# A change to a kernel

A Trainium2 kernel in raw Bass for eight cores. Each change is traced through the code before it is run; then its result is given, and at the end why.

## The inputs

From the reference program:

~~~python
D_MODEL = 1024
BATCH = 16
SEQ = 256
DEPTH = 2
DEC_BATCH = 2
DEC_SEQ = 1024
GRID_W = 64
N_RET_HEADS = 4
RET_DK = 128
RET_DV = 256
RET_CHUNK = 128
N_GMLP_GROUPS = 4
GMLP_CH = 128
GMLP_CHUNK = 128
RET_QK_W = N_RET_HEADS * RET_DK
RET_V_W = N_RET_HEADS * RET_DV
GMLP_W = N_GMLP_GROUPS * GMLP_CH
EVEN_IN_W = 2 * RET_QK_W + 2 * RET_V_W + 2 * GMLP_W
EVEN_OUT_W = RET_V_W + GMLP_W
CONV_CH = D_MODEL
CONV_K = 3
D_FF = 4 * D_MODEL
N_MOD = 6
EPS = 1e-6
def setup_inputs(seed: int = 0) -> dict:
    key = jax.random.key(seed)
    ks = jax.random.split(key, 32)
    nrm = lambda k, shape, s: jax.random.normal(k, shape, jnp.float32) * s
    d = D_MODEL
    inp = {}
    inp["x_prompt"] = nrm(ks[0], (BATCH, SEQ, d), 1.0)
    inp["x_sample"] = nrm(ks[1], (DEC_BATCH, DEC_SEQ, d), 1.0)
    inp["state_l0_ret"] = nrm(ks[2], (DEC_BATCH, 2, N_RET_HEADS, RET_DK, RET_DV), 0.5)
    inp["c"] = nrm(ks[3], (DEC_BATCH, d), 1.0)
    inp["c_ctx"] = nrm(ks[4], (d,), 1.0)
    inp["l0_norm1"] = 1.0 + nrm(ks[5], (d,), 0.1)
    inp["l0_w_in"] = nrm(ks[6], (d, EVEN_IN_W), d ** -0.5)
    inp["l0_ret_decay_exp"] = (5.0 + jnp.arange(N_RET_HEADS, dtype=jnp.float32))[None, :] + nrm(ks[7], (2, N_RET_HEADS), 0.1)
    inp["l0_gmlp_ws"] = nrm(ks[8], (N_GMLP_GROUPS, GMLP_CHUNK, GMLP_CHUNK), GMLP_CHUNK ** -0.5)
    inp["l0_gmlp_b"] = 1.0 + nrm(ks[9], (N_GMLP_GROUPS, GMLP_CHUNK), 0.1)
    inp["l0_w_out"] = nrm(ks[10], (EVEN_OUT_W, d), EVEN_OUT_W ** -0.5)
    inp["l0_norm2"] = 1.0 + nrm(ks[11], (d,), 0.1)
    inp["l0_w_mod"] = nrm(ks[12], (d, N_MOD * d), 0.5 * d ** -0.5)
    inp["l0_b_mod"] = nrm(ks[13], (N_MOD * d,), 0.02)
    inp["l0_ffn_w1"] = nrm(ks[14], (d, D_FF), d ** -0.5)
    inp["l0_ffn_w2"] = nrm(ks[15], (D_FF, d), D_FF ** -0.5)
    inp["l1_norm1"] = 1.0 + nrm(ks[16], (d,), 0.1)
    inp["l1_w_in"] = nrm(ks[17], (d, 3 * CONV_CH), d ** -0.5)
    inp["l1_conv_w"] = nrm(ks[18], (CONV_K, CONV_CH), CONV_K ** -0.5)
    inp["l1_w_out"] = nrm(ks[19], (CONV_CH, d), CONV_CH ** -0.5)
    inp["l1_norm2"] = 1.0 + nrm(ks[20], (d,), 0.1)
    inp["l1_w_mod"] = nrm(ks[21], (d, N_MOD * d), 0.5 * d ** -0.5)
    inp["l1_b_mod"] = nrm(ks[22], (N_MOD * d,), 0.02)
    inp["l1_ffn_w1"] = nrm(ks[23], (d, D_FF), d ** -0.5)
    inp["l1_ffn_w2"] = nrm(ks[24], (D_FF, d), D_FF ** -0.5)
    inp["final_norm"] = 1.0 + nrm(ks[25], (d,), 0.1)
    return inp
~~~

## The kernel

This version passes the check below. Parts that the changes do not touch are left out, as marked.

~~~python
import numpy as np
import concourse.bass as bass
import concourse.mybir as mybir
from concourse.bass_utils import run_bass_kernel_spmd
F32 = mybir.dt.float32
BF16 = mybir.dt.bfloat16
AF = mybir.ActivationFunctionType
OP = mybir.AluOpType
D = 1024
NT = 768
HW = 784
EPS = 1e-6
# ... lines 13 to 16 left out
GRPS = [(0, 512, 0), (512, 768, 1)]
SEGS = [(2, 256), (4, 64)]
# ... lines 19 to 25 left out
    def up(self, *key, by=1):
        self.n += by
        self.counts[(self.name,) + key] = self.n
        return self.h, by
    def at(self, *key):
        return self.h, self.counts.get((self.name,) + key, 1)
# ... lines 32 to 51 left out
def weight_stream():
# ... lines 53 to 59 left out
    for l in (0, 1):
        if l == 1:
            placed = 0
            for m in range(8):
                while placed < (3 * m + 2) // 4 + 1:
                    s.append(("in1", 1, placed))
                    placed += 1
                if m in MODS_IN1:
                    s.append(("mod",) + MODS_IN1[m])
            s += [("out1", 1, b) for b in range(2)]
        for b in range(8):
            s.append(("w1", l, b))
            if b in MODS_W1[l]:
                s.append(("mod",) + MODS_W1[l][b])
        for m in range(8):
            s.append(("w2", l, m))
            if l == 0 and m in MODS_W2:
                s.append(("mod",) + MODS_W2[m])
# ... lines 78 to 80 left out
    for key in BEHIND:
# ... lines 82 to 84 left out
def _build(nc, counts):
    def din(name, shape):
        return nc.dram_tensor(name, list(shape), F32, kind="ExternalInput").ap()
    xin = din("xin", [128, 8, NT])
# ... lines 89 to 107 left out
    W[("out1", 1)] = din("l1_w_out", [2, 128, 4096])
    y_out = nc.dram_tensor("y", [D, NT], F32, kind="ExternalOutput").ap()
    ns_out = nc.dram_tensor("ns", [2, 2, 4, 128, 256], F32, kind="ExternalOutput").ap()
    pos = {"at": (nc.sbuf_base + 63) // 64 * 64}
    def sb(name, shape, dt=F32):
        size = 4 if dt == F32 else 2
        for n in shape[1:]:
            size *= n
        t = nc.alloc_sbuf_tensor_at(name, list(shape), dt, offset=pos["at"])
        pos["at"] += (size + 31) // 32 * 32
        assert pos["at"] <= 229368, (name, pos["at"])
        return t
    xT = sb("xT", [128, 8, NT])
    hT = sb("hT", [128, 8, HW], BF16)
    ring = [sb(f"ring{i}", [128, 4096], BF16) for i in range(NSLOT)]
    ident = sb("ident", [128, 128])
    ones_bf = sb("ones_bf", [128, 128], BF16)
    vecAT = sb("vecAT", [128, 96])
    vecBT = sb("vecBT", [128, 80])
# ... lines 127 to 139 left out
    nsq = sb("nsq", [128, 2, NT], BF16)
    rstd = sb("rstd", [128, NT])
    wbias = [sb(f"wbias{i}", [128, 32, 2]) for i in range(3)]
    at_tq = pos["at"]
    tq = [sb(f"tq{i}", [128, NT]) for i in range(3)]
# ... lines 145 to 158 left out
    qT = sb("qT", [128, 4, NT], BF16)
    at_k = pos["at"]
    kT = sb("kT", [128, 4, NT], BF16)
# ... lines 162 to 165 left out
    uT = sb("uT", [128, 4, NT])
    zone = pos["at"]
    pos["at"] = at_u
    gmT = sb("gmT", [128, 4, 2 * NT], BF16)
    pos["at"] = at_k
    xr = sb("xr", [128, 8, NT])
# ... lines 172 to 188 left out
    onorm = sb("onorm", [128, 8, NT], BF16)
    pos["at"] = at_o
    zg = sb("zg", [128, 6, 512])
    sqR = sb("sqR", [128, 2, 2, 256], BF16)
    pos["at"] = zone + 32768
    Sfp = sb("Sfp", [128, 3, 2, 256])
    pos["at"] = base
    mixT = sb("mixT", [128, 8, NT], BF16)
    pos["at"] = at_qd
    gtmp = sb("gtmp", [128, 2, NT])
# ... lines 199 to 205 stand in the diff
    scB = sb("scB", [128, 2, D], BF16)
    prod = sb("prod", [128, 2, D], BF16)
    identb = sb("identb", [128, 128], BF16)
    macc = sb("macc", [128, 2, 4, 2])
    pos["at"] = base
    mix1T = sb("mix1T", [128, 8, NT], BF16)
    PS = [nc.alloc_psum_tensor(f"ps{i}", [128, 512], F32) for i in range(8)]
    mm = Sig(nc, "matmuls_done", counts)
    ac = Sig(nc, "activations_done", counts)
    ve = Sig(nc, "vector_done", counts)
    po = Sig(nc, "power_done", counts)
    slot = [Sig(nc, f"slot{i}_filled", counts) for i in range(NSLOT)]
    ld = {n: Sig(nc, f"{n}_loaded", counts) for n in
          ("ident", "vA", "vB", "tri", "qrow", "rde", "cols", "gws", "gb", "s0", "xo0", "xo1", "xo2") + tuple(f"x{k}" for k in range(8))}
# ... lines 220 to 225 left out
    for i, key in enumerate(stream):
# ... lines 227 to 241 left out
    def sp_program(sp):
        for k in range(0, 8, 2):
            sp.dma_start(out=xT[:, k:k + 2, :], in_=xin[:, k:k + 2, :]).then_inc(*ld[f"x{k}"].up(0, by=16))
        sp.dma_start(out=vecBT[:, :], in_=vecB[:, :]).then_inc(*ld["vB"].up(0, by=16))
# ... lines 246 to 250 left out
        sp.dma_start(out=ident[:, :], in_=ident_d[:, :]).then_inc(*ld["ident"].up(0, by=16))
# ... lines 252 to 261 left out
        for gi, (a, b_, c) in enumerate(GRPS):
# ... lines 263 to 268 left out
    def pool_program(pool):
# ... lines 270 to 286 left out
        for t in range(6):
# ... lines 288 to 291 left out
            pool.tensor_tensor(bst[:, r, 11:12], bst[:, r, 10:11], mhalf[:, 0:1], OP.pow).then_inc(*po.up("z_rstd", t))
        for i in range(15, NP):
            load(i)
    def pe_program(pe):
        readers = {b: [] for b in range(8)}
        def claim(b):
            for s in readers[b]:
                pe.wait_ge(*s)
            readers[b] = []
        def group(out, pairs):
            n = len(pairs)
            for i, (l, r) in enumerate(pairs):
                inst = pe.matmul(out, l, r, start=(i == 0), stop=(i == n - 1))
            return inst
        def transposes(items):
            for o, i_, n in items:
                inst = pe.transpose(o, i_, ident[0:n, 0:n])
            return inst
        def stats(n, k):
# ... lines 311 to 313 left out
            if k == first:
                claim(6)
                claim(7)
# ... lines 317 to 322 left out
        def modulation(l, which, half, b):
            key = ("mod", l, which, half)
            pe.wait_ge(*piece_ready(key))
            claim(b)
            w = piece(key)
            for j in range(4):
                inst = group(PS[b][:, 2 * j:2 * j + 2], [(w[:, k, j * 128:(j + 1) * 128], scT[:, k, :]) for k in range(8)])
            inst.then_inc(*mm.up("piece", key))
# ... lines 331 to 350 left out
        for half in range(2):
# ... lines 352 to 361 left out
            for k in range(4 * half, 4 * half + 4):
                pe.wait_ge(*ac.at("h", 0, k))
                pe.wait_ge(*ve.at("h", 0, k))
                for m in range(4):
                    wt = w[:, k, m * 128:(m + 1) * 128]
                    inst = pe.matmul(PS[4 + m // 2][:, m % 2 * 256:m % 2 * 256 + 256], wt, hT[:, k, 512:768], start=(k == 0 and m % 2 == 0),
                                     stop=(k == 7), skip_group_check=True)
                    if k == 7:
                        inst.then_inc(*mm.up("q", m, 1))
                    inst = pe.matmul(PS[m][:, :], wt, hT[:, k, 0:512], start=(k == 0), stop=(k == 7))
                    if k == 7:
                        inst.then_inc(*mm.up("q", m, 0))
# ... lines 374 to 377 left out
        def turned(m):
            b = 6 + m % 2
            claim(b)
            if m == 0:
                pe.wait_ge(*ld["ident"].at(0))
            pe.wait_ge(*ac.at("kf", m))
            for t in range(4):
                inst = pe.transpose(PS[b][:, t * 128:(t + 1) * 128], kf[:, m % 2, t * 128:(t + 1) * 128], ident[:, :])
            inst.then_inc(*mm.up("kt", m))
# ... lines 387 to 419 left out
        def other_kv(t):
# ... lines 421 to 429 left out
            for hv in range(2):
                if t == 0:
                    pe.wait_ge(*piece_ready(("in0", 0, IN0[f"v{hv}"])))
# ... lines 433 to 435 left out
        def other_states(t):
# ... lines 437 to 442 left out
            for h in range(4):
                pe.matmul(PS[4 + h][:, 0:256], kso[:, r, 0, h * 128:(h + 1) * 128], vo[:, r, h * 256:(h + 1) * 256],
                          start=(t == 0), stop=(t == 5), skip_group_check=True)
                inst = pe.matmul(PS[4 + h][:, 256:512], kso[:, r, 1, h * 128:(h + 1) * 128], vo[:, r, h * 256:(h + 1) * 256],
                                 start=False, stop=(t == 5), skip_group_check=True)
                if t == 5:
                    inst.then_inc(*mm.up("So", 5, h))
            if t < 5:
                inst.then_inc(*mm.up("So", t))
# ... lines 452 to 459 left out
        def v_group(i):
            t, hv = 2 * (i // 4) + i % 2, i // 2 % 2
# ... lines 462 to 464 left out
        def scores(j):
# ... lines 466 to 470 left out
            for jt in range(2):
                inst = pe.matmul(PS[4][:, jt * 256:(jt + 1) * 256], kT[:, h, s * 256 + jt * 128:s * 256 + (jt + 1) * 128],
                                 qT[:, h, s * 256:(s + 1) * 256], start=True, stop=True)
            inst.then_inc(*mm.up("scores", j))
            readers[4] = [ve.at("PT", j)]
        def out_T(j):
# ... lines 477 to 486 left out
            for et in range(2):
# ... lines 488 to 492 left out
                inst = group(PS[b][:, et * 256:(et + 1) * 256], terms)
            inst.then_inc(*mm.up("o", j))
            readers[b] = [ve.at("onorm", j)]
        def final_state(j):
# ... lines 497 to 499 left out
            for d in range(2):
                inst = group(PS[b][:, d * 256:(d + 1) * 256], [(ksc[:, 2 * s + jt, d, h * 128:(h + 1) * 128],
                                                                v_tok[:, 2 * s + jt, h * 256:(h + 1) * 256]) for jt in range(2)])
            inst.then_inc(*mm.up("S_final", j))
# ... lines 504 to 514 left out
        def spatial(t):
# ... lines 516 to 520 left out
            for g in range(4):
                inst = pe.matmul(PS[b][:, g * 128:(g + 1) * 128], zn[:, t, g * 128:(g + 1) * 128], wsT[:, g, :], start=True, stop=True)
            inst.then_inc(*mm.up("sv", t))
# ... lines 524 to 548 left out
        def g_unit(m, between=None):
# ... lines 550 to 553 left out
            for gi in (1, 0):
                a, b_, c = GRPS[gi]
                b = gbank[("g", m)][gi]
                claim(b)
# ... lines 558 to 578 left out
        def chunk(key, gi, w, m, rhs, width, ks, first, last):
            b = pbank[key] + gi
            if first:
                claim(b)
            for k in ks:
                inst = pe.matmul(PS[b][:, 0:width], w[:, k, m * 128:(m + 1) * 128], rhs(k), start=(first and k == ks[0]),
                                 stop=(last and k == ks[-1]))
            if last:
                inst.then_inc(*mm.up(*key, gi))
# ... lines 588 to 591 left out
        nA, nB = (lambda k: mix1T[:, k, 0:512]), (lambda k: mix1T[:, k, 512:768])
# ... lines 593 to 595 left out
        def mod_behind(table, at):
            if at in table and table[at][:2] not in MOD_ROWS:
                key = ("mod",) + table[at]
                modulation(*table[at], pbank[key])
        def conditions(c):
            b = pbank[("cond", c)]
            if c == 0:
                pe.wait_ge(*ve.at("identb"))
            for k in range(8):
                if k % 4 == 0:
                    claim(b + k // 4)
                inst = pe.matmul(PS[b + k // 4][:, k % 4 * 128:(k % 4 + 1) * 128], scT[:, k, c:c + 1].broadcast_to([128, 128]), identb[:, :],
                                 start=True, stop=True)
            inst.then_inc(*mm.up("cond_row", c))
            for h in range(2):
                readers[b + h] = [ve.at("cond_row", c)]
        def freed(key, *what):
            for gi in range(2):
                readers[pbank[key] + gi] = [s(gi) for s in what]
# ... lines 615 to 629 left out
        for mg in range(2):
# ... lines 631 to 633 left out
        for mg in range(2):
            chunk(("out0", mg), 1, w, mg, mB, 256, order[11:], False, True)
            chunk(("out0", mg), 0, w, mg, mA, 512, order[11:], False, True)
        for mg in range(8):
# ... lines 638 to 644 left out
            freed(key, lambda gi: ve.at("x", 1, mg, gi))
# ... lines 646 to 652 left out
        def mlp_up(l, n):
# ... lines 654 to 656 left out
            for m in range(32):
# ... lines 658 to 663 left out
                freed(key, lambda gi: ve.at("t", l, m, gi))
# ... lines 665 to 667 left out
        for mg in range(8):
# ... lines 669 to 674 left out
                chunk(key, 0, w, 0, aA, 512, list(range(28)), True, False)
                pe.wait_ge(*ac.at("a", 0, 31))
                chunk(key, 1, w, 0, aB, 256, list(range(28, 32)), False, True)
                chunk(key, 0, w, 0, aA, 512, list(range(28, 32)), False, True)
            else:
                chunk(key, 1, w, 0, aB, 256, list(range(32)), True, True)
                chunk(key, 0, w, 0, aA, 512, list(range(32)), True, True)
            freed(key, lambda gi: ve.at("x", 2, mg, gi))
            mm.mark("piece", key)
# ... lines 684 to 705 stand in the diff
        for m in range(8):
            for j, part in enumerate(("cg", "hv", "bg")):
                key = (part, m)
                u = 3 * m + j
                pk = ("in1", 1, u // 4)
                if u >= 2:
                    if u % 4 == 0:
                        pe.wait_ge(*piece_ready(pk))
                    from_h(key, piece(pk), u % 4, list(range(8)), True, True)
# ... lines 715 to 722 stand in the diff
        pe.wait_ge(*ve.at("mix1", 6, 0))
# ... lines 724 to 731 stand in the diff
            chunk(("out1", mg), 0, w, mg, nA, 512, [7], False, True)
        for mg in range(8):
            key = ("out1", mg)
            pk = ("out1", 1, mg // 4)
            if mg == 4:
                pe.wait_ge(*piece_ready(pk))
            if mg >= 2:
                chunk(key, 1, piece(pk), mg % 4, nB, 256, list(range(8)), True, True)
                chunk(key, 0, piece(pk), mg % 4, nA, 512, list(range(8)), True, True)
            freed(key, lambda gi: ve.at("x", 3, mg, gi))
# ... lines 742 to 746 left out
        def last_stats(gi, k):
            a, b_, c = GRPS[gi]
# ... lines 749 to 751 left out
            if k == 5:
                claim(b)
            pe.wait_ge(*(ve if k == 5 else ac).at("nsq", 4, k, gi))
            pe.matmul(PS[b][:, 0:b_ - a], ones_bf[:, :], nsq[:, k % 2, a:b_], start=(k == 5), stop=(k == 7)).then_inc(*mm.up("ss", 4, k, gi))
        def last_part(gi, mg, ks):
            pk = ("w2", 1, mg)
            b = (8 * gi + mg) % 6
            if ks[0] == 0:
                claim(b)
# ... lines 761 to 763 left out
            a, b_, c = GRPS[gi]
            for k in ks:
                inst = pe.matmul(PS[b][:, 0:b_ - a], w[:, k, :], aT[:, k, a:b_], start=(k == 0), stop=(k == 31))
            if ks[-1] == 31:
                inst.then_inc(*mm.up("w2", 1, mg, gi))
# ... lines 769 to 775 left out
        for gi in range(2):
            for mg in range(8):
# ... lines 778 to 781 left out
                elif gi == 1:
# ... lines 783 to 785 left out
    def act_program(act):
        act.wait_ge(*ld["vB"].at(0))
        for c in range(2):
            act.activation(scT[:, :, c], vecBT[:, 40 + 8 * c:48 + 8 * c], AF.Silu).then_inc(*ac.up("cond"))
# ... lines 790 to 798 left out
        def inv_rms(n, gi, *ss):
            a, b_, c = GRPS[gi]
            act.wait_ge(*mm.at("ss", n, 7, *ss))
            act.activation(rstd[:, a:b_], PS[6 + gi][:, 0:b_ - a], AF.Ln, scale=1.0 / D, bias=EPS).then_inc(*ac.up("ln", n, gi))
            act.wait_ge(*ac.at("ln", n, gi))
            act.activation(rstd[:, a:b_], rstd[:, a:b_], AF.Exp, scale=-0.5).then_inc(*ac.up("rstd", n, gi))
# ... lines 805 to 811 left out
        act.activation(lgB[:, :], rdeT[:, :], AF.Exp, scale=-float(np.log(2.0))).then_inc(*ac.up("g0"))
        act.wait_ge(*ac.at("g0"))
        act.activation(lgB[:, :], lgB[:, :], AF.Ln, scale=-1.0, bias=1.0).then_inc(*ac.up("lg"))
        act.wait_ge(*ac.at("lg"))
        for d in range(2):
            ds = slice(4 * d, 4 * d + 4)
            act.activation(c0B[:, ds], lgB[:, ds], AF.Exp, scale=colsT[:, 4 + d:5 + d]).then_inc(*ac.up("c0B"))
            for jt in range(2):
                act.activation(kd[:, jt, ds], lgB[:, ds], AF.Exp, scale=colsT[:, 2 * d + jt:2 * d + jt + 1]).then_inc(*ac.up("kd"))
            for t in range(6):
                act.activation(kdo[:, t, ds], lgB[:, ds], AF.Exp, scale=colsT[:, 6 + 2 * t + d:7 + 2 * t + d]).then_inc(*ac.up("kdo"))
        def h_out(half):
            act.wait_ge(*ve.at("Amod", 0, 0, half))
            act.wait_ge(*ve.at("mod", 0, 0, half))
            for k in range(4 * half, 4 * half + 4):
                act.wait_ge(*ve.at("xr", k))
                act.activation(hT[:, k, 0:512], xr[:, k, 0:512], AF.Identity, scale=Amod[:, 0, k, 0:1],
                               bias=mod[0][:, k, 0:1]).then_inc(*ac.up("h", 0, k))
        h_out(0)
        act.wait_ge(*ve.at("tri"))
        for h in range(4):
            if h > 0:
                act.wait_ge(*ve.at("mask", h - 1))
            for d in range(2):
                act.activation(dec[:, d, :], tp[:, d, :], AF.Exp, scale=lgB[:, 4 * d + h:4 * d + h + 1]).then_inc(*ac.up("decay", h, d))
        h_out(1)
        act.wait_ge(*ld["qrow"].at(0))
        for d in range(2):
            for h in range(4):
                act.activation(qdec[:, d, h, :], qrow[:, d, :], AF.Exp, scale=lgB[:, 4 * d + h:4 * d + h + 1]).then_inc(*ac.up("qdec"))
        for m in range(4):
            act.wait_ge(*mm.at("q", m, 0))
            act.activation(qT[:, m, 0:512], PS[m][:, :], AF.Copy).then_inc(*ac.up("qT", m))
        def k_out(m):
            b = 2 * (m % 3)
            act.wait_ge(*mm.at("k", m, 1))
            act.activation(kT[:, m, 512:768], PS[b + 1][:, 0:256], AF.Copy).then_inc(*ac.up("kTB", m))
# ... lines 849 to 854 left out
            act.activation(kf[:, m % 2, :], PS[b][:, :], AF.Copy).then_inc(*ac.up("kf", m))
        def k_turned(m):
            act.wait_ge(*mm.at("kt", m))
            src = PS[6 + m % 2][:, :].rearrange("p (s j n) -> p j s n", s=2, j=2)
            for jt in range(2):
                act.activation(ksc[:, :, 1, m * 128:(m + 1) * 128].rearrange("p (s j) n -> p j s n", j=2)[:, jt], src[:, jt], AF.Copy,
                               scale=kd[:, jt, 4 + m:5 + m]).then_inc(*ac.up("ksc", m))
# ... lines 862 to 866 left out
        def other_rms(b, bk):
# ... lines 868 to 871 left out
            act.activation(ro, PS[bk][:, 0:256], AF.Ln, scale=1.0 / D, bias=EPS).then_inc(*ac.up("oln", b))
            act.wait_ge(*ac.at("oln", b))
            act.activation(ro, ro, AF.Exp, scale=-0.5).then_inc(*ac.up("ors", b))
        def other_h(b):
# ... lines 876 to 878 left out
            for k in range(4):
                act.activation(hoN[:, b % 2, k, :], xo[:, b, k, :], AF.Identity, scale=Amod[:, 0, k, 1:2],
                               bias=mod[0][:, k, 1:2]).then_inc(*ac.up("ho", b))
        def u_out(m):
            act.wait_ge(*mm.at("u", m, 0))
            act.activation(uT[:, m, 0:512], PS[2 * ((m + 1) % 3)][:, :], AF.Copy).then_inc(*ac.up("u", m))
# ... lines 885 to 903 left out
        for t in range(6):
            for hv in range(2):
                act.wait_ge(*mm.at("vo", t, hv))
                if t >= 2 and hv == 0:
                    act.wait_ge(*mm.at("So", t - 2))
                if t == 0 and hv == 0:
                    act.wait_ge(*mm.at("kt", 3))
                act.activation(vo[:, t % 2, hv * 512:(hv + 1) * 512], PS[obank[("vo", t, hv)]][:, :], AF.Copy).then_inc(*ac.up("vo", t, hv))
# ... lines 912 to 925 left out
        def z_norm(t):
# ... lines 927 to 929 left out
            act.activation(zn[:, t, :], zg[:, t, :], AF.Identity, scale=bst[:, t, 11:12], bias=bst[:, t, 12:13]).then_inc(*ac.up("zn", t))
# ... lines 931 to 937 left out
        def v_out(t):
            act.wait_ge(*mm.at("v", t, 0))
            act.activation(v_tok[:, t, 0:512], PS[vbank[("v", 4 * (t // 2) + t % 2)]][:, :], AF.Copy).then_inc(*ac.up("v", t))
        def state_out(j):
# ... lines 942 to 946 left out
            act.activation(Sfp[:, j % 3, :, :], PS[vbank[("St", j)]][:, :].rearrange("p (d e) -> p d e", d=2), AF.Copy
# ... lines 948 to 954 left out
        def o_rms(j):
# ... lines 956 to 959 left out
            act.activation(ro, PS[7][:, j % 2 * 256:(j % 2 + 1) * 256], AF.Ln, scale=4.0 / 256.0, bias=4.0 * EPS).then_inc(*ac.up("rln", j))
            act.wait_ge(*ac.at("rln", j))
            act.activation(ro, ro, AF.Exp, scale=-0.5).then_inc(*ac.up("ror", j))
        for i in range(12):
            if i % 4 < 2:
                v_out(2 * (i // 4) + i % 4)
            if i in (2, 3):
                t = i - 2
                act.wait_ge(*mm.at("v", t, 1))
                act.activation(v_tok[:, t, 512:1024], PS[vbank[("v", i)]][:, :], AF.Copy).then_inc(*ac.up("v1", t))
# ... lines 970 to 979 left out
        def g_out(m):
            if m >= 2:
                act.wait_ge(*ve.at("mix", m - 2))
            for gi in (1, 0):
                a, b_, c = GRPS[gi]
                act.wait_ge(*mm.at("g", m, gi))
                act.activation(gtmp[:, m % 2, a:b_], PS[gbank[("g", m)][gi]][:, 0:b_ - a], AF.Tanh, scale=0.5).then_inc(*ac.up("tanh", m, gi))
# ... lines 987 to 989 left out
        def resid(n, l, ni):
            for mg in range(8):
# ... lines 992 to 997 left out
                for gi in (1, 0):
                    a, b_, c = GRPS[gi]
                    act.activation(hT[:, mg, a:b_], xT[:, mg, a:b_], AF.Copy, scale=Amod[:, l * 2 + ni, mg, c:c + 1]
# ... lines 1001 to 1005 left out
        def mlp_up(l):
            for m in range(32):
                for gi in (1, 0):
                    a, b_, c = GRPS[gi]
                    act.wait_ge(*ve.at("t", l, m, gi))
                    act.activation(rl[:, m % 2, a:b_], tq[m % 3][:, a:b_], AF.Relu, bias=wbias[2 * l][:, m, c:c + 1]
                                   ).then_inc(*ac.up("relu", l, m, gi))
                act.wait_ge(*ac.at("relu", l, m, 0))
                act.activation(aT[:, m, :], rl[:, m % 2, :], AF.Square).then_inc(*ac.up("a", l, m))
        resid(1, 0, 1)
        wait_phase(act, "gate", ve, mm)
        for j in (5, 6, 7):
# ... lines 1018 to 1031 stand in the diff
            a, b_, c = GRPS[gi]
            for mg in range(8):
                act.wait_ge(*ve.at("x", 4, mg, gi))
                if mg < 6:
                    if mg >= 2:
                        act.wait_ge(*ve.at("sqsum", 4, max(mg - 2, 1), gi))
                    act.activation(tq[mg % 2][:, a:b_], xT[:, mg, a:b_], AF.Square).then_inc(*ac.up("nsq", 4, mg, gi))
                else:
                    if mg == 7:
# ... lines 1041 to 1045 left out
    def dve_program(dve):
# ... lines 1047 to 1049 left out
        for d, sign in ((0, 1.0), (1, -1.0)):
            dve.tensor_scalar(tp[:, d, :], triT[:, :], sign, 0.0, OP.mult, OP.max).then_inc(*ve.up("tri"))
        dve.tensor_scalar(ip[:, 0, :], triT[:, :], 0.0, SDK, OP.is_ge, OP.mult).then_inc(*ve.up("ind"))
        dve.tensor_scalar(ip[:, 1, :], triT[:, :], 0.0, SDK, OP.is_le, OP.mult).then_inc(*ve.up("ind"))
        def modulation(l, which, half, b):
            j0 = which * 8 + half * 4
            dve.wait_ge(*mm.at("piece", ("mod", l, which, half)))
            for c in range(2):
                dve.tensor_tensor(mod[l][:, j0:j0 + 4, c], PS[b][:, 0:8].rearrange("p (j c) -> p j c", c=2)[:, :, c],
                                  vecAT[:, l * 48 + j0:l * 48 + j0 + 4], OP.add).then_inc(*ve.up("mod", l, which, half))
            scales(l, which, half)
        done = []
        def mod_rows(l, which, half, steps):
# ... lines 1063 to 1068 left out
            for i in steps:
# ... lines 1070 to 1072 left out
                elif done:
                    dve.wait_ge(*ve.at("mod_step", done[-1], 6 + i))
                dve.scalar_tensor_tensor(prod[:, c, :], w[:, j, :], 1.0, scB[:, c, :], OP.mult, OP.mult, accum_out=macc[:, r, j, c:c + 1]
                                         ).then_inc(*ve.up("mod_step", key, i))
            if steps[-1] == 7:
                done.append(key)
                ve.mark("piece", key)
                dve.wait_ge(*ve.at("piece", key))
                for c in range(2):
                    dve.tensor_tensor(mod[l][:, j0:j0 + 4, c], macc[:, r, :, c], vecAT[:, l * 48 + j0:l * 48 + j0 + 4], OP.add
                                      ).then_inc(*ve.up("mod", l, which, half))
                scales(l, which, half)
        def scales(l, which, half):
            j0 = which * 8 + half * 4
            if which in (1, 4):
                ni = 0 if which == 1 else 1
                dve.wait_ge(*ve.at("mod", l, which, half))
                for c in range(2):
                    dve.scalar_tensor_tensor(Amod[:, l * 2 + ni, 4 * half:4 * half + 4, c], mod[l][:, j0:j0 + 4, c], 1.0,
                                             vecBT[:, (l * 2 + ni) * 8 + 4 * half:(l * 2 + ni) * 8 + 4 * half + 4], OP.add, OP.mult
                                             ).then_inc(*ve.up("Amod", l, ni, half))
        def mod_behind(table, at):
            if at in table and table[at][:2] not in MOD_ROWS:
                modulation(*table[at], pbank[("mod",) + table[at]])
        def conditions(c):
            b = pbank[("cond", c)]
# ... lines 1099 to 1103 left out
        def x_rms(ks):
            for k in ks:
                dve.wait_ge(*ld[f"x{k // 2 * 2}"].at(0))
                dve.tensor_tensor(xr[:, k, :], xT[:, k, :], rstd[:, :], OP.mult).then_inc(*ve.up("xr", k))
        def h_out(half):
# ... lines 1109 to 1113 left out
            for k in range(4 * half, 4 * half + 4):
                dve.tensor_scalar(hT[:, k, 512:768], xr[:, k, 512:768], Amod[:, 0, k, 1:2], mod[0][:, k, 1:2], OP.mult, OP.add
                                  ).then_inc(*ve.up("h", 0, k))
        for gi in range(2):
# ... lines 1118 to 1122 left out
        dve.tensor_scalar(kdo[:, :, :], kdo[:, :, :], SDK, None, OP.mult).then_inc(*ve.up("kdo"))
        dve.tensor_scalar(kd[:, :, :], kd[:, :, :], SDK, None, OP.mult).then_inc(*ve.up("kd"))
        dve.wait_ge(*ve.at("ind"))
        for h in range(4):
            dve.wait_ge(*ac.at("decay", h, 1))
            dve.tensor_tensor(dec[:, :, :], dec[:, :, :], ip[:, :, :], OP.mult).then_inc(*ve.up("half", h))
            dve.wait_ge(*ve.at("half", h))
            for jt, x0 in ((0, 128), (1, 0)):
                dve.tensor_tensor(Mm[:, h, jt, :], dec[:, 0, x0:x0 + 256], dec[:, 1, x0:x0 + 256], OP.add).then_inc(*ve.up("mask", h))
        h_out(1)
        dve.wait_ge(*ac.at("qdec"))
        for m in range(4):
# ... lines 1135 to 1137 left out
            for d in range(2):
                dve.tensor_tensor(qdT[:, d, m, :], src, qdec[:, d, m, :], OP.mult).then_inc(*ve.up("qdT", m))
# ... lines 1140 to 1142 left out
        def k_turned(m):
            dve.wait_ge(*ac.at("ksc", m))
            src = PS[6 + m % 2][:, :].rearrange("p (s j n) -> p j s n", s=2, j=2)
            for jt in range(2):
                dve.tensor_scalar(ksc[:, :, 0, m * 128:(m + 1) * 128].rearrange("p (s j) n -> p j s n", j=2)[:, jt], src[:, jt],
                                  kd[:, jt, m:m + 1], None, OP.mult).then_inc(*ve.up("ksc", m))
        def other_norm(b):
            ro = rstd[:, b * 256:(b + 1) * 256]
            dve.wait_ge(*ac.at("ors", b))
            for half in range(2):
                ks = slice(4 * half, 4 * half + 4)
                dve.tensor_tensor(xo[:, b, ks, :], xo[:, b, ks, :], ro.unsqueeze(1).broadcast_to([128, 4, 256]), OP.mult
# ... lines 1155 to 1158 left out
            for k in range(4, 8):
                dve.tensor_scalar(hoN[:, b % 2, k, :], xo[:, b, k, :], Amod[:, 0, k, 1:2], mod[0][:, k, 1:2], OP.mult, OP.add
# ... lines 1161 to 1164 left out
        def other_k(t):
# ... lines 1166 to 1168 left out
            for d in range(2):
                dve.tensor_tensor(kso[:, t % 2, d, :].rearrange("p (h n) -> p h n", h=4),
                                  PS[obank[("ko", t)]][:, :].rearrange("p (h n) -> p h n", h=4),
                                  kdo[:, t, 4 * d:4 * d + 4].unsqueeze(2).broadcast_to([128, 4, 128]), OP.mult).then_inc(*ve.up("kso", t))
# ... lines 1173 to 1186 left out
        for t in range(6):
# ... lines 1188 to 1190 left out
            if t == 3:
                dve.wait_ge(*ld["s0"].at(0))
                for j in range(8):
                    dve.tensor_scalar(SinF[:, j, :], SinF[:, j, :], c0B[:, j:j + 1], None, OP.mult).then_inc(*ve.up("SinF0"))
        def z_stats(t):
# ... lines 1196 to 1200 left out
            dve.tensor_scalar(bst[:, t, 10:11], bst[:, t, 9:10], EPS, None, OP.add).then_inc(*ve.up("z_var", t))
        def z_shift(t):
            dve.wait_ge(*po.at("z_rstd", t))
            dve.scalar_tensor_tensor(bst[:, t, 12:13], bst[:, t, 8:9], -1.0, bst[:, t, 11:12], OP.mult, OP.mult).then_inc(*ve.up("z_shift", t))
        def gm_out(t):
# ... lines 1206 to 1210 left out
            dve.tensor_tensor(ps, ps, gbB[:, :, :], OP.add).then_inc(*ve.up("gmt", t))
            dve.wait_ge(*ve.at("gmt", t))
            dve.tensor_tensor(gmT[:, :, t * 128:(t + 1) * 128], ps, uT[:, :, t * 128:(t + 1) * 128], OP.mult).then_inc(*ve.up("gm", t))
# ... lines 1214 to 1216 left out
        def Sin(h):
            dve.wait_ge(*mm.at("So", 5, h))
            dve.tensor_tensor(Sin4[:, :, h, :], SinF4[:, :, h, :], PS[4 + h][:, :].rearrange("p (d e) -> p d e", d=2), OP.add
# ... lines 1220 to 1238 left out
        def mask(j):
# ... lines 1240 to 1242 left out
            dve.tensor_tensor(PT[:, j % 6, :, :], PS[4][:, :].rearrange("p (j n) -> p j n", j=2), Mm[:, j % 4, :, :], OP.mult
                              ).then_inc(*ve.up("PT", j))
        def o_out(j):
# ... lines 1246 to 1248 left out
            dve.tensor_tensor(onorm[:, 2 * h:2 * h + 2, s * 256:(s + 1) * 256], PS[(3, 5, 6)[j % 3]][:, :].rearrange("p (e n) -> p e n", e=2),
                              ro.unsqueeze(1).broadcast_to([128, 2, 256]), OP.mult).then_inc(*ve.up("onorm", j))
# ... lines 1251 to 1262 left out
        def gate(m):
            for gi in (1, 0):
                a, b_, c = GRPS[gi]
                dve.wait_ge(*ac.at("tanh", m, gi))
                dve.scalar_tensor_tensor(gtmp[:, m % 2, a:b_], gtmp[:, m % 2, a:b_], 1.0, PS[gbank[("g", m)][gi]][:, 0:b_ - a], OP.add, OP.mult
                                         ).then_inc(*ve.up("gate", m, gi))
            dve.wait_ge(*ve.at("gate", m, 0))
            dve.tensor_tensor(mixT[:, m, :], gtmp[:, m % 2, :], onorm[:, m, :], OP.mult).then_inc(*ve.up("mix", m))
# ... lines 1271 to 1275 left out
        def add_square(n, k, a, b_, *gi):
# ... lines 1277 to 1279 left out
            if k == 1:
                dve.tensor_tensor(tq[2][:, a:b_], tq[0][:, a:b_], tq[1][:, a:b_], OP.add).then_inc(*ve.up("sqsum", n, k, *gi))
                return
            dve.wait_ge(*ve.at("sqsum", n, k - 1, *gi))
            if k < 5:
                dve.tensor_tensor(tq[2][:, a:b_], tq[2][:, a:b_], tq[k % 2][:, a:b_], OP.add).then_inc(*ve.up("sqsum", n, k, *gi))
            else:
                dve.tensor_tensor(nsq[:, 1, a:b_], tq[2][:, a:b_], tq[1][:, a:b_], OP.add).then_inc(*ve.up("nsq", n, k, *gi))
        def resid(n, l, which, key, table, sh_l, sh_which):
            if n == 1:
                dve.tensor_copy(identb[:, :], ident[:, :]).then_inc(*ve.up("identb"))
# ... lines 1291 to 1293 left out
            for mg in range(8):
                for gi in (1, 0):
                    a, b_, c = GRPS[gi]
# ... lines 1297 to 1299 left out
                    dve.scalar_tensor_tensor(xT[:, mg, a:b_], PS[pbank[key + (mg,)] + gi][:, 0:b_ - a],
                                             mod[l][:, which * 8 + mg, c:c + 1], xT[:, mg, a:b_], OP.mult, OP.add
                                             ).then_inc(*ve.up("x", n, mg, gi))
                add_square(n, mg - 1, 0, NT)
# ... lines 1304 to 1311 left out
                    mod_rows(1, 1, 1, range(6))
                if n == 2 and mg == 1:
                    mod_rows(1, 1, 1, range(6, 8))
                    mod_rows(1, 0, 0, range(4))
                if n == 2 and mg == 2:
                    mod_rows(1, 0, 0, range(4, 8))
                    mod_rows(1, 0, 1, range(2))
                if n == 2 and mg == 3:
                    mod_rows(1, 0, 1, range(2, 8))
# ... lines 1321 to 1335 stand in the diff
        def mlp_up(l, n):
            for m in range(32):
                if m >= 3:
                    dve.wait_ge(*ac.at("relu", l, m - 3, 0))
                scaled(n, ("w1", l, m), tq[m % 3], wbias[2 * l][:, m, :], "t", l, m)
                if m == 0:
                    dve.wait_ge(*ve.at("cond_row", 1))
                if m % 2 == 1:
                    mod_rows(l, 5, m // 16, [m // 2 % 8])
        resid(1, 0, 2, ("out0",), MODS_OUT0, 0, 3)
# ... lines 1346 to 1357 stand in the diff
            scaled(2, ("cg", m), tq[m % 2], wbias[1][:, 3 * m, :], "cg", m)
            if m > 0:
# ... lines 1360 to 1366 stand in the diff
                dve.wait_ge(*ac.at("c", m, gi))
                dve.scalar_tensor_tensor(xc[:, m % 2, a:b_], tq[2][:, a:b_], wbias[1][:, 3 * m + 1, c:c + 1], cS[:, m % 2, a:b_],
                                         OP.add, OP.mult).then_inc(*ve.up("xc", m, gi))
            scaled(2, ("bg", m), tb[:, m % 2, :], wbias[1][:, 3 * m + 2, :], "bg", m)
            mod_behind(MODS_IN1, m)
        mixed(7)
        resid(3, 1, 2, ("out1",), {}, 1, 3)
        mlp_up(1, 3)
        def norm_out(k, gi):
            a, b_, c = GRPS[gi]
# ... lines 1377 to 1379 left out
            dve.scalar_tensor_tensor(xT[:, k, a:b_], xT[:, k, a:b_], vecBT[:, 32 + k:33 + k], rstd[:, a:b_], OP.mult, OP.mult
                                     ).then_inc(*ve.up("y", k, gi))
        for gi in range(2):
            a, b_, c = GRPS[gi]
            for mg in range(8):
# ... lines 1385 to 1387 left out
                dve.scalar_tensor_tensor(xT[:, mg, a:b_], PS[(8 * gi + mg) % 6][:, 0:b_ - a], mod[1][:, 40 + mg, c:c + 1],
                                         xT[:, mg, a:b_], OP.mult, OP.add).then_inc(*ve.up("x", 4, mg, gi))
# ... lines 1390 to 1395 left out
    obank, vbank, gbank, pbank = {}, {}, {}, {}
    turns = []
    for t in range(6):
        turns += [("ko", t), ("vo", t, 0), ("vo", t, 1)]
        if t == 2:
            turns.append(("osum", 2))
    for i, key in enumerate(turns):
        obank[key] = i % 4
    turns = [("z", t) for t in range(6)]
    for i in range(12):
        turns.append(("v", i))
        if 3 <= i < 11:
            turns.append(("St", i - 3))
    for i, key in enumerate(turns):
        vbank[key] = i % 3
    turns = []
    for m in range(8):
        turns.append(("g", m))
        if m in MODS_GATE:
            turns.append(("mod",) + MODS_GATE[m])
    for i, key in enumerate(turns):
        gbank[key] = ((0, 1), (2, 4), (5, 3), (6, 7))[i % 4]
    pairs = []
    for mg in range(8):
        pairs.append(("out0", mg))
        if mg in MODS_OUT0:
            pairs.append(("mod",) + MODS_OUT0[mg])
        if mg in (5, 6):
            pairs.append(("cond", mg - 5))
    for l in (0, 1):
# ... lines 1426 to 1437 stand in the diff
            for mg in range(8):
                pairs.append(("w2", 0, mg))
                if mg in MODS_W2 and MODS_W2[mg][:2] not in MOD_ROWS:
                    pairs.append(("mod",) + MODS_W2[mg])
    for i, key in enumerate(pairs):
        pbank[key] = 2 * (i % 3)
    sp_program(nc.sync)
    pool_program(nc.gpsimd)
    pe_program(nc.tensor)
# ... lines 1447 to 1452 left out
def kernel(**inp):
# ... lines 1454 to 1459 left out
    ident = np.eye(128, dtype=np.float32)
# ... lines 1461 to 1467 left out
    shared = {
        "vecA": vecA, "tri": tri, "qrow": qrow, "gb": gb, "rde": rde, "ident_d": ident,
# ... lines 1470 to 1486 left out
    for core in range(8):
# ... lines 1488 to 1511 left out
        m.update({"xin": np.ascontiguousarray(xin.T.reshape(8, 128, NT).transpose(1, 0, 2)),
# ... lines 1513 to 1515 left out
        in_maps.append(m)
# ... lines 1517 to 1520 left out
    for core in range(8):
# ... lines 1522 to 1529 left out
~~~

## The check

Each version is built for the chip and then run in the instruction-level simulator with its race detector on. The run must end, and the outputs must be finite and agree with the reference within bounds. A version can fail by a data race, a semaphore race, a deadlock, NaN or inf, wrong values, a read of memory that it has not written, or a refusal by the build. The simulator fills memory that was never written with NaN and refuses most reads of bytes that still belong to an earlier tile. The race detector takes semaphore waits and drains, with what follows from them, as order. Queue order serves between TensorE's matmuls and transposes, except in the row-tile case below; on another engine it does not order a compute instruction's write after an earlier compute instruction's read, whatever the distance. It also counts as data races, when nothing orders them, two engines on one PSUM bank and 32-partition quadrant, reads included; two matmuls from different row tiles of one tiling mode into one bank and quadrant; and two Pool instructions in which different Q7 cores both read or both write the same 16 partitions, the cores being counted from each operand's start partition. A wait on an engine's compute instruction covers its earlier compute instructions. Most reads of SBUF or PSUM bytes last written under another tensor's name are refused, padding included.

## Change 1, to the kernel above

~~~diff
--- before.py
+++ after.py
@@ -199,7 +199,7 @@
     pos["at"] = base
     aT = sb("aT", [128, 32, NT], BF16)
     rl = sb("rl", [128, 2, NT])
-    dg = sb("dg", [128, 24, 128], BF16)
+    taps = sb("taps", [128, 2, NT])
     cS = sb("cS", [128, 2, NT])
     xc = sb("xc", [128, 2, NT], BF16)
     tb = sb("tb", [128, 2, NT])
@@ -684,22 +684,6 @@
             if mg > 1:
                 stats(2, mg - 2)
             mod_behind(MODS_W2, mg)
-        def conv(m):
-            r = m % 2
-            pe.wait_ge(*ve.at("xc", m, 0))
-            for gi in (1, 0):
-                a, b_, c = GRPS[gi]
-                b = pbank[("conv", m)] + gi
-                nseg, n = SEGS[gi]
-                claim(b)
-                pe.matmul(PS[b][:, 0:b_ - a], dg[:, 8 + m, :], xc[:, r, a:b_], start=True, stop=False)
-                for s in range(nseg):
-                    o0 = s * n
-                    pe.matmul(PS[b][:, o0 + 1:o0 + n], dg[:, m, :], xc[:, r, a + o0:a + o0 + n - 1], start=False, stop=False)
-                    inst = pe.matmul(PS[b][:, o0:o0 + n - 1], dg[:, 16 + m, :], xc[:, r, a + o0 + 1:a + o0 + n], start=False,
-                                     stop=(s == nseg - 1))
-                inst.then_inc(*mm.up("conv", m, gi))
-            freed(("conv", m), lambda gi: ve.at("mix1", m, gi))
         pe.wait_ge(*piece_ready(("in1", 1, 0)))
         w = piece(("in1", 1, 0))
         first_two(2, [("cg", 0), ("hv", 0)], [w, w], [0, 1])
@@ -715,8 +699,6 @@
                 freed(key, lambda gi: ve.at(part, m, gi))
                 if u % 4 == 3:
                     mm.mark("piece", pk)
-                if j == 0 and m > 0:
-                    conv(m - 1)
             mod_behind(MODS_IN1, m)
         pe.wait_ge(*piece_ready(("out1", 1, 0)))
         w = piece(("out1", 1, 0))
@@ -724,8 +706,6 @@
         for mg in range(2):
             chunk(("out1", mg), 1, w, mg, nB, 256, list(range(7)), True, False)
             chunk(("out1", mg), 0, w, mg, nA, 512, list(range(7)), True, False)
-            if mg == 0:
-                conv(7)
         pe.wait_ge(*ve.at("mix1", 7, 0))
         for mg in range(2):
             chunk(("out1", mg), 1, w, mg, nB, 256, [7], False, True)
@@ -1018,14 +998,27 @@
             act.wait_ge(*st_ns[j % 3].at(j))
         mlp_up(0)
         resid(2, 1, 0)
+        def column_bias(m, j, part):
+            act.wait_ge(*mm.at(part, m, 1))
+            act.activation(wbias[1][:, 3 * m + j, :], PS[pbank[(part, m)] + 1][:, 256:258], AF.Copy).then_inc(*ac.up("bias", part, m))
         for m in range(8):
+            column_bias(m, 0, "cg")
             if m >= 2:
                 act.wait_ge(*ve.at("xc", m - 2, 0))
+            act.wait_ge(*ac.at("bias", "cg", m))
             for gi in (1, 0):
                 a, b_, c = GRPS[gi]
                 act.wait_ge(*ve.at("cg", m, gi))
                 act.activation(cS[:, m % 2, a:b_], tq[m % 2][:, a:b_], AF.Identity, bias=wbias[1][:, 3 * m, c:c + 1]
                                ).then_inc(*ac.up("c", m, gi))
+            column_bias(m, 1, "hv")
+            column_bias(m, 2, "bg")
+            if m >= 2:
+                act.wait_ge(*ve.at("mix1", m - 2, 0))
+            for gi in (1, 0):
+                a, b_, c = GRPS[gi]
+                act.wait_ge(*ve.at("xc", m, gi))
+                act.activation(taps[:, m % 2, a:b_], xc[:, m % 2, a:b_], AF.Copy, scale=vecBT[:, 64 + m:65 + m]).then_inc(*ac.up("mid", m, gi))
         resid(3, 1, 1)
         mlp_up(1)
         for gi in range(2):
@@ -1321,15 +1314,14 @@
                 if mg == 6:
                     dve.wait_ge(*ve.at("mod", sh_l, sh_which, 1))
                     dve.tensor_copy(hT[:, :, 768:770], mod[sh_l][:, sh_which * 8:sh_which * 8 + 8, :]).then_inc(*ve.up("sh", n))
-                if n == 2:
-                    for j in range(3 * mg, 3 * mg + 3):
-                        dve.tensor_scalar(dg[:, j, :], ident[:, :], vecBT[:, 56 + j:57 + j], None, OP.mult).then_inc(*ve.up("dg"))
         def scaled(n, key, out, bias, *sig):
             for gi in (1, 0):
                 a, b_, c = GRPS[gi]
                 b = pbank[key] + gi
                 dve.wait_ge(*mm.at(*key, gi))
-                if gi == 1:
+                if gi == 1 and n == 2:
+                    dve.wait_ge(*ac.at("bias", *sig))
+                elif gi == 1:
                     dve.tensor_copy(bias, PS[b][:, 256:258]).then_inc(*ve.up("bias", *sig))
                 dve.wait_ge(*ac.at("rstd", n, gi))
                 dve.tensor_tensor(out[:, a:b_], PS[b][:, 0:b_ - a], rstd[:, a:b_], OP.mult).then_inc(*ve.up(*sig, gi))
@@ -1346,12 +1338,29 @@
         mlp_up(0, 1)
         resid(2, 0, 5, ("w2", 0), MODS_W2, 1, 0)
         def mixed(m):
+            r = m % 2
             for gi in (1, 0):
                 a, b_, c = GRPS[gi]
-                dve.wait_ge(*mm.at("conv", m, gi))
+                nseg, n = SEGS[gi]
+                x3 = xc[:, r, a:b_].rearrange("p (s n) -> p s n", s=nseg)
+                t3 = taps[:, r, a:b_].rearrange("p (s n) -> p s n", s=nseg)
+                dve.wait_ge(*ac.at("mid", m, gi))
+                dve.scalar_tensor_tensor(t3[:, :, 1:n], x3[:, :, 0:n - 1], vecBT[:, 56 + m:57 + m], t3[:, :, 1:n], OP.mult, OP.add
+                                         ).then_inc(*ve.up("left", m, gi))
+            for gi in (1, 0):
+                a, b_, c = GRPS[gi]
+                nseg, n = SEGS[gi]
+                x3 = xc[:, r, a:b_].rearrange("p (s n) -> p s n", s=nseg)
+                t3 = taps[:, r, a:b_].rearrange("p (s n) -> p s n", s=nseg)
+                dve.wait_ge(*ve.at("left", m, gi))
+                dve.scalar_tensor_tensor(t3[:, :, 0:n - 1], x3[:, :, 1:n], vecBT[:, 72 + m:73 + m], t3[:, :, 0:n - 1], OP.mult, OP.add
+                                         ).then_inc(*ve.up("right", m, gi))
+            for gi in (1, 0):
+                a, b_, c = GRPS[gi]
+                dve.wait_ge(*ve.at("right", m, gi))
                 dve.wait_ge(*ve.at("bg", m, gi))
-                dve.scalar_tensor_tensor(mix1T[:, m, a:b_], tb[:, m % 2, a:b_], wbias[1][:, 3 * m + 2, c:c + 1],
-                                         PS[pbank[("conv", m)] + gi][:, 0:b_ - a], OP.add, OP.mult).then_inc(*ve.up("mix1", m, gi))
+                dve.scalar_tensor_tensor(mix1T[:, m, a:b_], tb[:, r, a:b_], wbias[1][:, 3 * m + 2, c:c + 1], taps[:, r, a:b_], OP.add, OP.mult
+                                         ).then_inc(*ve.up("mix1", m, gi))
         for m in range(8):
             if m >= 2:
                 dve.wait_ge(*ac.at("c", m - 2, 0))
@@ -1360,7 +1369,7 @@
                 mixed(m - 1)
             scaled(2, ("hv", m), tq[2], wbias[1][:, 3 * m + 1, :], "hv", m)
             if m >= 2:
-                dve.wait_ge(*mm.at("conv", m - 2, 0))
+                dve.wait_ge(*ac.at("mid", m - 2, 0))
             for gi in (1, 0):
                 a, b_, c = GRPS[gi]
                 dve.wait_ge(*ve.at("hv", m, gi))
@@ -1426,12 +1435,10 @@
         if l == 1:
             for m in range(8):
                 pairs.append(("cg", m))
-                if m > 0:
-                    pairs.append(("conv", m - 1))
                 pairs += [("hv", m), ("bg", m)]
                 if m in MODS_IN1:
                     pairs.append(("mod",) + MODS_IN1[m])
-            pairs += [("out1", 0), ("conv", 7)] + [("out1", mg) for mg in range(1, 8)]
+            pairs += [("out1", mg) for mg in range(8)]
         for m in range(32):
             pairs.append(("w1", l, m))
         if l == 0:
~~~

### Trace

1. The diff, hunk by hunk.
 - SBUF: `dg` [128,24,128] BF16 gives way to `taps` [128,2,NT] F32.
 - PE: `conv(m)`, its call after each `cg`, and `conv(7)` between the `out1` chunks are removed.
 - ACT: adds `column_bias` (PSUM columns 256:258 to `wbias[1]`), a wait on it before `c`, a wait on `mix1` m-2, and the middle tap `mid` into `taps`.
 - DVE `resid`: the `dg` fills go.
 - DVE `scaled`: for n == 2 a wait on the ACT bias replaces the copy.
 - DVE `mixed`: adds `left` and `right` on `taps`, then `mix1` from `taps` rather than PSUM.
 - DVE loop: the wait before `xc` moves from `conv` m-2 to `mid` m-2.
 - `pairs`: the eight `conv` entries go, so later `pbank` values shift.

2. Space and ownership. `dg` took 24*128*2 = 6144 bytes; `taps` takes 2*768*4 = 6144. So `cS`, `xc`, `tb`, `scB` and the rest keep their offsets. ACT `mid` writes columns 0:512 and 512:768 of a slot before DVE reads that slot, so no byte of the old owner is read. ACT reaches `mid` after `resid(2, 1, 0)` and after its `st_ns` waits, and `dg` was filled in these same bytes earlier, during DVE's `resid(2)`. Nothing printed puts a late tenant there.

3. Are the taps the same numbers? Old weights were `dg[:, m]`, `dg[:, 8 + m]`, `dg[:, 16 + m]`, being `vecBT` columns 56+m, 64+m, 72+m. The new scalars are 56+m for left, 64+m for middle, 72+m for right; the last is 79 of 80. Old left sent inputs o0..o0+n-2 to outputs o0+1..o0+n-1; new `left` reads `x3[:, :, 0:n - 1]` into `t3[:, :, 1:n]`. Right mirrors it. Segments are 2 of 256 and 4 of 64, which cover 512 and 256, so edges stay within a segment. Sums are now fp32 in SBUF.

4. Legality. `left` and `right` take bf16 and fp32 SBUF tensors starting at partition 0, a [128,1] fp32 scalar and an fp32 output. The one-element shift starts at 2 bytes, a whole bf16 element, as the Trainium skill's SBUF page asks. Output and `in1` are the same elements, so there is no shifted overlap. `AF.Copy` with a pointer scale already appears in `k_turned`.

5. PSUM sharing: can ACT's read of bank `pbank + 1` meet another engine? ACT waits `mm.at(part, m, 1)`, the last matmul in that bank for the key. DVE's gi = 1 read comes after `dve.wait_ge(*ac.at("bias", *sig))`, with sig ("cg", m), ("hv", m) or ("bg", m), matching the `up`. The next PE claim waits `ve.at(part, m, 1)`, which follows DVE's wait and hence ACT's read. DVE's gi = 0 read is in the other bank. The Trainium skill's PSUM page counts ACT against DVE reads as a collision; this chain keeps them apart.

6. Readers of `wbias[1]`. ACT `c` uses column 3m after `act.wait_ge(*ac.at("bias", "cg", m))`. DVE `xc` uses 3m+1 after the wait in `scaled` hv; `mix1` uses 3m+2 after the one in bg. `mlp_up` uses `wbias[0]` and `wbias[2]`, and passes n = 1 and 3, so it keeps its own copy.

7. Deadlock, m = 0: ACT does bias cg, then `c` (needs DVE cg, which needs that bias), bias hv, bias bg, then `mid` (needs `xc` 0). DVE does cg 0, hv 0, `xc` 0, bg 0. PE supplies all three. m = 1: DVE cg 1, then `mixed(0)` needs `mid` 0, which needs only PE bg 0 and `xc` 0. m = 5: ACT `mid` 5 needs `mix1` 3, issued by DVE in iteration 4. m = 7: `mixed(7)` follows bg 7 and needs `mid` 7. PE's bg m claims banks freed in iteration m-1, by `cg`, by bg or by a modulation, never by anything later. No cycle forms.

8. Slot reuse of `taps`, `xc`, `cS`. `mid` m overwrites slot m%2 after `ve.at("mix1", m - 2, 0)`; gi runs (1, 0), so 0 is last. `xc` m overwrites after `mid` m-2, which covers only ACT's read. DVE's own reads in `left`/`right` m-2 need a completion wait: `mixed(m - 2)` waits `ve.at("right", m-2, gi)` for both groups in iteration m-1, before `xc` m. `cS` keeps its wait on `xc` m-2.

9. Waits that went with `conv`. Formerly PE's claim of a bank freed by `mix1` ordered, through later matmuls, DVE's rewrite of `tb`. Is `tb[:, m % 2]` still protected? `scaled` bg m overwrites what `mix1` m-2 read. In iteration m, `mixed(m - 1)` waits on `left` m-1, a later count of the one DVE semaphore than `mix1` m-2, so the read is over. The same wait covers `tq[2]`: `xc` m-1 read it before `left` m-1, and hv m writes it afterwards. For the following `resid(3)`, `mixed(7)` waits on `left` 7, past `xc` 7; ACT's read of `tq[1]` in `c` 7 is passed by its wait on `xc` 7.

10. Read after write on DVE. `left` reads `xc` and `taps` after `mid`, itself after `xc`. `right` waits `left`; `mix1` waits `right` and `bg`. Each group's columns are disjoint.

11. Bank rotation. `pbank` is assigned over the shortened list, consecutive keys still three pairs apart, and PE claims before each first chunk. `out1` 0 and 1 sit open together in different pairs; their claims wait on `cg`, `hv` or `bg` 7, or a modulation, all processed by DVE without those chunks. PE then waits `mix1` 7, which needs bg 7, `xc` 7 and ACT's `mid` 7. Layer 1's `w2` uses banks (8*gi+mg)%6 with claims, indifferent to the shift.

12. Forecast. Some lines, such as `from_h` and parts of `resid`, are not printed. The riskiest new access is ACT's read of PSUM columns 256:258 beside DVE's read of that bank, closed by `dve.wait_ge(*ac.at("bias", *sig))`. Next is the `tb` reuse, closed by the wait on `left`. No printed line leaves a fault open, so the version is expected to pass.

Verdict before the run: it passes the check (chance of passing: 90 in 100).

### Result

The version passed the check. It also gave the right result on a Trainium2 chip.

## Why change 1 passed

A near version failed with a data race:

~~~text
PsumBankConflict: PSUM bank conflict (core 0): Activation READ(ps1) and the earlier DVE READ(ps1) both use PSUM bank 1, partitions 0-31, and nothing orders them: the earlier instruction is DVE instruction #431 and engine Activation is only synchronized with DVE instructions through #430.
Prior Instruction I-7369 : DVE TensorTensor out=[dt.float32@tq0_75_set+512:[[768, 128], [1, 256]]] in=[dt.float32@ps1_set:[[512, 128], [1, 256]], dt.float32@rstd_71_set+512:[[768, 128], [1, 256]]] op=AluOpType.mult  update:S[vector_done]++1
[cut]
~~~

From that version to this one:

~~~diff
--- before.py
+++ after.py
@@ -697,5 +697,5 @@
                         pe.wait_ge(*piece_ready(pk))
                     from_h(key, piece(pk), u % 4, list(range(8)), True, True)
-                freed(key, lambda gi: ve.at(part, m, gi), lambda gi: ac.at("bias", part, m))
+                freed(key, lambda gi: ve.at(part, m, gi))
                 if u % 4 == 3:
                     mm.mark("piece", pk)
@@ -1320,5 +1320,7 @@
                 b = pbank[key] + gi
                 dve.wait_ge(*mm.at(*key, gi))
-                if gi == 1 and n != 2:
+                if gi == 1 and n == 2:
+                    dve.wait_ge(*ac.at("bias", *sig))
+                elif gi == 1:
                     dve.tensor_copy(bias, PS[b][:, 256:258]).then_inc(*ve.up("bias", *sig))
                 dve.wait_ge(*ac.at("rstd", n, gi))
@@ -1354,5 +1356,4 @@
                 dve.scalar_tensor_tensor(t3[:, :, 0:n - 1], x3[:, :, 1:n], vecBT[:, 72 + m:73 + m], t3[:, :, 0:n - 1], OP.mult, OP.add
                                          ).then_inc(*ve.up("right", m, gi))
-            dve.wait_ge(*ac.at("bias", "bg", m))
             for gi in (1, 0):
                 a, b_, c = GRPS[gi]
@@ -1370,5 +1371,4 @@
             if m >= 2:
                 dve.wait_ge(*ac.at("mid", m - 2, 0))
-            dve.wait_ge(*ac.at("bias", "hv", m))
             for gi in (1, 0):
                 a, b_, c = GRPS[gi]
~~~

The place most easily broken is the bank `pbank[(part, m)] + 1`. `column_bias` makes ACT read its columns 256:258, while DVE's `scaled` reads columns 0:256 of the same bank for gi = 1. The check counts two engines on one bank and quadrant as a conflict, reads included, and the Trainium skill's PSUM page reports wrong data from ScalarE reads against VectorE reads, even at disjoint columns.

Both engines wait for the same matmul, `mm.at(part, m, 1)`, which orders neither against the other. The line that does is `dve.wait_ge(*ac.at("bias", *sig))` inside `scaled`, before DVE's `tensor_tensor` from that bank. PE's next claim then needs only `ve.at(part, m, 1)`, since DVE's read follows ACT's.

The near version skipped the copy for n == 2 without waiting there. Its waits on `("bias", "hv", m)` and `("bias", "bg", m)` came later, before the values in `wbias[1]` were used: they protected the SBUF data, not the bank. Its message names the pair: ACT READ(ps1) against DVE's TensorTensor from `ps1` columns 0:256 into `tq0` at +512, with ACT synchronized only through DVE #430 and the read at #431. Output and multiply match `scaled` at gi = 1; `tq0` makes `cg` likely.

In the kernel before the change, DVE did both reads itself.

The trace in hindsight. The forecast was right. Step 5 decided it: it paired `mm.at(part, m, 1)` with the new DVE wait and carried the order on to PE's claim; the near version's conflict is exactly what that wait removes. Step 12 also named this as the riskiest access. Recounted: 6144 bytes for both `dg` and `taps`, tap columns 56, 64 and 72 with 79 the last, and slot reuse at distance two, all agree with the code. One phrase of step 11 is false as written: by `pbank[key] = 2 * (i % 3)` consecutive keys lie in neighbouring pairs, and it is keys sharing a pair that stand three keys apart; its conclusion does not change. Step 2's "Nothing printed puts a late tenant there" and step 11's claims rest partly on lines left out, such as `from_h`; the simulator pass settles those only for the simulator, while the chip run shows a right result without proving every order.

To carry over. When a PSUM read moves to another engine while the old engine still reads that bank, check for a wait between the two reads themselves; a common wait on the matmul, or a later wait on the copied value, does not order them.
